# A change to a kernel

A Trainium2 kernel in raw Bass. Each change is traced through the code before it is run; then its result is given, and at the end why.

## The inputs

From the reference program:

~~~python
D_MODEL = 1024
BATCH = 1
SEQ = 256
DEPTH = 2
N_RET_HEADS = 4
RET_HEAD_DIM = 128
RET_WIDTH = N_RET_HEADS * RET_HEAD_DIM
POOL_WINDOWS = (2, 4, 8, 16)
POOL_GROUP_DIM = 128
POOL_WIDTH = len(POOL_WINDOWS) * POOL_GROUP_DIM
MIX_WIDTH = RET_WIDTH + POOL_WIDTH
IN_WIDTH = 4 * RET_WIDTH + POOL_WIDTH
CHUNK = 128
ROPE_BASE = 10000.0
CONV_WIDTH = 31
D_FF = -(-8 * D_MODEL // (3 * 256)) * 256
EPS = 1e-6
N_EVEN = (DEPTH + 1) // 2
N_ODD = DEPTH // 2
N_MIXERS = 2
CONV_WIDTH_2 = 3
HEAD_DIM = 64
N_Q_HEADS = D_MODEL // HEAD_DIM
N_KV_HEADS = 4
GROUP = N_Q_HEADS // N_KV_HEADS
WINDOW = 128
BLOCK = 128
D_FF_2 = ((8 * D_MODEL // 3 + 255) // 256) * 256
QKV_WIDTH = (N_Q_HEADS + 2 * N_KV_HEADS) * HEAD_DIM
N_CONV_LAYERS = (DEPTH + 1) // 2
N_ATTN_LAYERS = DEPTH // 2
_drawn_inputs = setup_inputs
def setup_inputs(seed=0):
    out = dict(first_inputs(seed))
    for name, value in second_inputs(seed + 1).items():
        if name != "x":
            out[name + "_2"] = value
    return out
def setup_inputs(seed=0):
    import zlib
    import numpy as np
    out = dict(_drawn_inputs(seed))
    spreads = {}
    factors = {'conv_b_pw1': 7.315,
     'conv_b_dw': 3.604,
     'conv_ln_b': 7.818,
     'conv_b_pw2': 4.713,
     'attn_q_gain_2': 5.508,
     'attn_k_gain_2': 7.588,
     'attn_sinks_2': 74.83}
    for name, (base, spread) in spreads.items():
        noise = np.random.default_rng([zlib.crc32(name.encode()), seed]).standard_normal(out[name].shape)
        drawn = base * np.exp(spread * noise) if base else spread * noise
        out[name] = __import__('jax').numpy.asarray(drawn.astype(out[name].dtype))
    for name, factor in factors.items():
        out[name] = (out[name] * factor).astype(out[name].dtype)
    return out
~~~

## The kernel

This version passes the check below. Parts that the changes do not touch are left out, as marked.

~~~python
from contextlib import ExitStack
import numpy as np
import concourse.bass as bass
from concourse import mybir
F32 = mybir.dt.float32
F32R = mybir.dt.float32r
I32 = mybir.dt.int32
ALU = mybir.AluOpType
ACT = mybir.ActivationFunctionType
AX = mybir.AxisListType
P = 128
D = 1024
T = 256
KD = D // P
FF = 2816
KF = FF // P
EPS = 1e-6
PIECE = 1024
# ... lines 19 to 44 stand in the diff
P2 = float(np.float32(np.round((TWO_PI - P1) * 2.0**17) / 2.0**17))
P3 = float(np.float32(np.round((TWO_PI - P1 - P2) * 2.0**27) / 2.0**27))
P4 = float(np.float32(TWO_PI - P1 - P2 - P3))
MAGIC = 1.5 * 2.0**23
HALF_PI = float(np.float32(np.pi / 2))
PI_IN = 3.1415925
G_QK, G_V, G_U, G_G, G_MO = 0, 64, 96, 128, 160
G_F0, G_PW1, G_PW2, G_F1 = 224, 752, 880, 944
G_CI, G_CO, G_F2 = 1472, 1664, 1728
G_Q0, G_KV, G_Q1, G_WO, G_F3 = 2256, 2288, 2320, 2352, 2416
TILES = 2944
PIECES = TILES // 8
G_FFN = (G_F0, G_F1, G_F2, G_F3)
UP_TILES = 16 * KF
def _marks():
    at = set(range(7, TILES, 8))
# ... lines 61 to 67 left out
def upto(g):
    assert g in MARKS
    return int(MARKED[g])
def stretch(ap, axis, n):
    shape = list(ap.shape)
    shape.insert(axis, n)
    return ap.unsqueeze(axis).broadcast_to(shape)
def halves(ap):
    return ap.rearrange("p (a b) -> p a b", a=2)
# ... lines 77 to 84 left out
ADD_AT = tally((i, 14 if i == 4 else 7) for i in range(8))
# ... lines 86 to 94 left out
    return KD * i + k + 1
def f_done(s, n):
    return FH_AT[s] + n + 1
UP_BANKS = (0, 1, 6, 2)
PAIRS = (0, 6, 4)
DOWN_BANKS = (3, 7, 6)
OUT_BANKS = (2, 3, 4, 5)
# ... lines 102 to 108 stand in the diff
        order += [("w", p, 0), ("w", p, 1)]
        if p < 6:
            order += [("s", p + 2, 0), ("s", p + 2, 1)]
        order.append(("v", p, 0))
        if p in (1, 2):
            order.append(("t", p + 1, 0))
    free = (0, 1, 6, 7)
    at = {key: free[n % 4] for n, key in enumerate(order)}
    before = {key: order[n - 4] if n >= 4 else None for n, key in enumerate(order)}
    return at, before
ATT_BANK, ATT_BEFORE = att_banks()
class Own:
    def __init__(self, sem):
        self.sem, self.n = sem, 0
    def mark(self, instruction):
# ... lines 124 to 130 stand in the diff
            return ctx.enter_context(nc.sbuf_tensor(name, shape, dt))
        def sem(name):
            return ctx.enter_context(nc.semaphore(name))
        raw_t = sb("raw_t", [P, RAW, CHUNK])
        hi_t = sb("hi_t", [P, RING, PIECE], F32R)
        lo_t = sb("lo_t", [P, RING, PIECE], F32R)
        h = sb("h", [P, KD, T])
        x2 = sb("x2", [P, KD, 2, T], F32R)
        f2 = sb("f2", [P, KF, 2, T], F32R)
        xh, xl, fh, fl = x2[:, :, 0, :], x2[:, :, 1, :], f2[:, :, 0, :], f2[:, :, 1, :]
        cst = sb("cst", [P, NCONST])
        col = sb("col", [P, NCOL])
        row = sb("row", [P, NROW])
        pw = sb("pw", [P, 4, P])
        one = sb("one", [P, P])
        mh = sb("mh", [P, 32])
        rbc = sb("rbc", [P, T])
        rb2 = sb("rb2", [P, T])
        ssum = sb("ssum", [P, T])
        sq = sb("sq", [P, 2, T])
        dg4 = sb("dg", [P, 4, P])
        st = sb("st", [P, 6, 2])
        ssum2 = sb("ssum2", [P, T])
        gg = sb("gg", [P, KD])
        scr = sb("scr", [P, SCR])
        banks = ctx.enter_context(nc.psum_tensor("banks", [P, 8, 512], F32))
        ident = cst[:, C_ID:C_ID + P]
        s_first, s_raw = sem("first"), [sem(f"raw{i}") for i in range(RAW)]
        s_x0, s_x1, s_cst, s_col0, s_col = sem("x0"), sem("x1"), sem("cst"), sem("col0"), sem("col")
        s_row, s_pw, s_pos, s_out = sem("row"), sem("pw"), sem("pos"), sem("out")
        s_hi, s_lo, s_tiles = sem("hi"), sem("lo"), sem("tiles")
        s_h, s_xh, s_xl, s_sq, s_ssum = sem("h"), sem("xh"), sem("xl"), sem("sq"), sem("ssum")
        s_one, s_mh, s_gg = sem("one"), sem("mh"), sem("gg")
        s_col_sums, s_mean, s_pow = sem("col_sums"), sem("mean"), sem("pow")
        s_dg, s_spread, s_rbc = sem("dg"), sem("spread"), sem("rbc")
        s_fh, s_fl = sem("fh"), sem("fl")
        dv, pl = Own(sem("dve_own")), Own(sem("pool_own"))
        def colv(name, i):
            return col[:, COLS[name] + i:COLS[name] + i + 1]
        def scratch(off, n):
            return scr[:, off:off + n]
# ... lines 172 to 180 left out
        def sync_program(e):
            e.dma_start(h[:, 0:2, :], xT[:, 0:2, :]).then_inc(s_x0, 16)
            e.dma_start(raw_t[:, 0, 0:PIECE], w[0, :, 0:PIECE]).then_inc(s_first, 16)
            e.dma_start(h[:, 2:8, :], xT[:, 2:8, :]).then_inc(s_x1, 16)
            e.dma_start(raw_t[:, 0, PIECE:CHUNK], w[0, :, PIECE:CHUNK]).then_inc(s_raw[0], 16)
            e.dma_start(col[:, FIRST_COLS:NCOL], cols[:, FIRST_COLS:NCOL]).then_inc(s_col, 16)
            load_chunk(e, 1)
            e.dma_start(cst[:, :], consts).then_inc(s_cst, 16)
            load_chunk(e, 2)
            e.dma_start(pw[:, :, :], poolw).then_inc(s_pw, 16)
# ... lines 191 to 196 stand in the diff
            e.wait_ge(s_out, 16 * KD)
        def raw_of(p):
            return raw_t[:, p // 2 % RAW, (p % 2) * PIECE:(p % 2 + 1) * PIECE]
        def arrived(e, p):
            if p == 0:
                e.wait_ge(s_first, 16)
            else:
                e.wait_ge(s_raw[p // 2 % RAW], 16 * (p // 2 // RAW + 1))
        def split_hi(e, p):
            arrived(e, p)
            if p >= RING:
                e.wait_ge(s_tiles, upto(8 * (p - RING) + 7))
            e.activation(hi_t[:, p % RING, :], raw_of(p), ACT.Copy).then_inc(s_hi, 1)
        def split_lo(e, p):
            if p >= RING:
                e.wait_ge(s_tiles, upto(8 * (p - RING) + 7))
            e.wait_ge(s_hi, p + 1)
            e.tensor_tensor(lo_t[:, p % RING, :], raw_of(p), hi_t[:, p % RING, :].bitcast(F32),
                            ALU.subtract).then_inc(s_lo, 1)
        hi_next, lo_next = [RING - 1], [RING - 1]
        def hi_to(e, c):
            while hi_next[0] < PIECES and 8 * (hi_next[0] - 4) + 3 <= c:
                split_hi(e, hi_next[0])
                hi_next[0] += 1
        def lo_to(e, c):
            while lo_next[0] < PIECES and 8 * (lo_next[0] - 3) + 3 <= c:
                split_lo(e, lo_next[0])
                lo_next[0] += 1
        def act_xh(e, i, k):
            if i:
                e.wait_ge(s_h, h_done(i, k))
            e.activation(xh[:, k, :], h[:, k, :], ACT.Copy, scale=gain(i, k)).then_inc(s_xh, 1)
        def dve_xl(e, i, k):
            e.wait_ge(s_xh, x_done(i, k))
            e.scalar_tensor_tensor(xl[:, k, :], h[:, k, :], gain(i, k), xh[:, k, :].bitcast(F32), ALU.mult,
                                   ALU.subtract).then_inc(s_xl, 1)
        def act_square(e, i, k):
            two = i == 4
            for n, (dst, by) in enumerate(((ssum, {}), (ssum2, {"scale": colv("fin_g", k)}))[:1 + two]):
                if k == 0:
                    if i and n == 0:
                        e.wait_ge(s_col_sums, i)
                    e.activation(dst[:, :], h[:, 0, :], ACT.Square, **by).then_inc(s_sq, 1)
                else:
                    add = ADD_AT[i] + (k - 1) * (1 + two) + n
                    if add >= 2:
                        e.wait_ge(s_ssum, add - 1)
                    e.activation(sq[:, add % 2, :], h[:, k, :], ACT.Square, **by).then_inc(s_sq, 1)
        def dve_square(e, i, k):
# ... lines 246 to 248 left out
            for n, dst in enumerate((ssum, ssum2)[:1 + two]):
                add = ADD_AT[i] + (k - 1) * (1 + two) + n
                if add > ADD_AT[i] + n:
                    e.wait_ge(s_ssum, add - two)
                e.wait_ge(s_sq, SQ_AT[i] + k * (1 + two) + n + 1)
                e.tensor_tensor(dst[:, :], dst[:, :], sq[:, add % 2, :], ALU.add).then_inc(s_ssum, 1)
# ... lines 255 to 259 left out
        def tile(e, g, dst, k, parts, first, last, arrives=None):
            slot, r = piece(e, g)
            c = slice(r * P, (r + 1) * P)
            if r == 0:
                e.wait_ge(s_hi, g // 8 + 1)
            if arrives:
                e.wait_ge(*arrives[0])
            e.matmul(dst, hi_t[:, slot, c], parts[:, k, 0, :], start=first, stop=False, skip_group_check=True)
            if arrives:
                e.wait_ge(*arrives[1])
            e.matmul(dst, hi_t[:, slot, c], parts[:, k, 1, :], start=False, stop=False, skip_group_check=True)
            if r == 0:
                e.wait_ge(s_lo, g // 8 + 1)
            m = e.matmul(dst, lo_t[:, slot, c], parts[:, k, 0, :], start=False, stop=last, skip_group_check=True)
            if g in MARKS:
                m.then_inc(s_tiles, 1)
        def broad_run(e, g, to, ks, parts, last_k, arrives=None):
# ... lines 277 to 287 stand in the diff
                e.wait_ge(s_lo, at)
            for j in range(n):
                slot, r = piece(e, g + j)
                m = e.matmul(banks[:, to[j], 0:T], lo_t[:, slot, r * P:(r + 1) * P], parts[:, ks[j], 0, :],
                             start=False, stop=ks[j] == last_k, skip_group_check=True)
                assert j == n - 1 or g + j not in MARKS
            if g + n - 1 in MARKS:
                m.then_inc(s_tiles, 1)
        def strip(e, g, dsts, k, first, last, arrives=None):
            slot, r = piece(e, g)
            c = slice(r * P, (r + 4) * P)
            for i in range(2):
# ... lines 300 to 302 left out
                if arrives and i == 0:
                    e.wait_ge(*arrives[0])
                e.matmul(dsts[i], xh[:, k, t], hi_t[:, slot, c], start=first, stop=False, skip_group_check=True)
                if arrives and i == 0:
                    e.wait_ge(*arrives[1])
# ... lines 308 to 311 left out
            if g + 3 in MARKS:
                m.then_inc(s_tiles, 1)
        def x_of(i, k):
            return (s_xh, x_done(i, k)), (s_xl, x_done(i, k))
        def f_of(s, n):
            return (s_fh, f_done(s, n)), (s_fl, f_done(s, n))
        def plain(e, dst, lhs, rhs, start=True, stop=True):
            return e.matmul(dst, lhs, rhs, start=start, stop=stop, skip_group_check=True)
        def pe_col_sums(e, i):
            ps = banks[:, rms_bank(i), :]
            e.wait_ge(s_ssum, squares_in(i))
            for n, sums in enumerate((ssum, ssum2)[:2 if i == 4 else 1]):
                for a in range(2):
                    m = plain(e, ps[:, 2 * n + a:2 * n + a + 1], sums[:, a * P:(a + 1) * P], one[:, 0:1])
            m.then_inc(s_col_sums, 1)
# ... lines 327 to 332 left out
        def pool_pow(e, i):
            e.wait_ge(s_mean, i + 1)
            e.tensor_tensor(st[:, 1, :], st[:, 0, :], mh[:, 0:2], ALU.pow).then_inc(s_pow, 1)
        def dve_dg(e, i):
            e.wait_ge(s_pow, i + 1)
            for n in range(4 if i == 4 else 2):
                src = st[:, 3 if i == 4 and n < 2 else 1, n % 2:n % 2 + 1]
                e.tensor_scalar(dg4[:, n, :], ident, src, None, ALU.mult).then_inc(s_dg, 1)
        def pe_spread(e, i):
            n = 4 if i == 4 else 2
            e.wait_ge(s_dg, DG_AT[i] + n)
            plain(e, banks[:, rms_bank(i), 0:n * P], one[:, :],
                  dg4[:, 0:n, :].rearrange("p a b -> p (a b)")).then_inc(s_spread, 1)
        def dve_rbc(e, i):
            e.wait_ge(s_spread, RBC_AT[i] + 1)
            e.tensor_copy(rbc[:, :], banks[:, rms_bank(i), 0:T]).then_inc(s_rbc, 1)
# ... lines 349 to 351 left out
        s_ring = [scratch(1536 + n * T, T) for n in range(2)]
        m_ring = [scratch(2048 + n * T, T) for n in range(2)]
        b_ring = [scratch(2560 + n * 512, 512) for n in range(2)]
        def pair_of(u, half):
            return banks[:, PAIRS[u % 3]:PAIRS[u % 3] + 2, half * T:(half + 1) * T]
        def pe_ffn(e, f):
# ... lines 358 to 364 stand in the diff
                for t in range(2):
                    if u == 2 and t == 0:
                        pe_col_sums(e, i)
                    broad_run(e, g0 + 16 * u + 8 * t, [PAIRS[u % 3] + t] * KD, range(KD), x2, KD - 1)
                    if u == 2 and t == 1:
                        pe_spread(e, i)
            for n in range(KD):
                if n >= 3:
                    e.wait_ge(s_h, h_done(i + 1, n - 3))
                bank, k = DOWN_BANKS[n % 3], 0
# ... lines 375 to 383 stand in the diff
            def gate(u):
                e.wait_ge(s_silu, KF * f + u + 1)
                e.tensor_tensor(m_ring[u % 2], s_ring[u % 2], t_ring[u % 3][:, T:2 * T], ALU.mult).then_inc(s_gated, 1)
            def low(u):
                e.wait_ge(s_fh, f_done(s, u))
                e.tensor_tensor(fl[:, u, :], m_ring[u % 2], fh[:, u, :].bitcast(F32), ALU.subtract).then_inc(s_fl, 1)
            def add(u):
                e.wait_ge(s_side, KF * f + u + 1)
                e.tensor_tensor(halves(t_ring[u % 3]), pair_of(u, 0), halves(b_ring[u % 2]), ALU.add).then_inc(s_up, 1)
# ... lines 393 to 399 left out
            for u in range(KF):
# ... lines 401 to 404 left out
                both = halves(t_ring[u % 3])
                e.wait_ge(s_up, KF * f + u + 1)
                e.tensor_tensor(both, both, stretch(rbc[:, :], 1, 2), ALU.mult).then_inc(s_scaled, 1)
# ... lines 408 to 415 left out
            for n in range(KD):
                c = g0 + UP_TILES + KF * (n + 1)
                lo_to(e, c)
                e.wait_ge(s_tiles, upto(c - 1))
# ... lines 420 to 422 left out
                e.tensor_tensor(h[:, n, :], ps[:, T:2 * T], h[:, n, :], ALU.add).then_inc(s_h, 1)
# ... lines 424 to 430 left out
        def act_ffn(e, f):
            i, g0, s = 2 * f + 1, G_FFN[f], 2 * f + 1
            def high(u):
                e.wait_ge(s_gated, KF * f + u + 1)
                e.activation(fh[:, u, :], m_ring[u % 2], ACT.Copy).then_inc(s_fh, 1)
            def side(u):
                e.wait_ge(s_tiles, upto(g0 + 16 * max(u, 1) + 15))
                if u >= 2:
                    e.wait_ge(s_up, KF * f + u - 1)
                e.activation(halves(b_ring[u % 2]), pair_of(u, 1), ACT.Copy).then_inc(s_side, 1)
# ... lines 441 to 470 left out
        def pe_out_block(e, s, g0, n_outer, order, j, n):
            dst = banks[:, OUT_BANKS[j // 2], (j % 2) * T:(j % 2 + 1) * T]
# ... lines 473 to 481 left out
        def dve_out(e, s, g0, n_outer, bias=None):
# ... lines 483 to 487 left out
            for pair in range(4):
# ... lines 489 to 492 left out
                if bias is None:
                    both = h[:, 2 * pair:2 * pair + 2, :]
# ... lines 495 to 664 left out
        def act_retention(e):
# ... lines 666 to 682 left out
            for half in range(2):
                e.wait_ge(s_pp, half + 1)
                for a in range(2):
                    gi = 2 * half + a
                    e.activation(fh[:, 4 + gi, :], banks[:, 6 + half, a * T:(a + 1) * T], ACT.Copy,
                                 scale=colv("pool_s", gi)).then_inc(s_fh, 1)
# ... lines 689 to 696 left out
        def dve_retention(e):
# ... lines 698 to 747 left out
            for half in range(2):
                e.wait_ge(s_fh, f_done(0, 2 * half + 1))
                for a in range(2):
                    gi = 2 * half + a
                    e.scalar_tensor_tensor(fl[:, 4 + gi, :], banks[:, 6 + half, a * T:(a + 1) * T], colv("pool_s", gi),
                                           fh[:, 4 + gi, :].bitcast(F32), ALU.mult, ALU.subtract).then_inc(s_fl, 1)
            for pr in range(2):
                lo_to(e, G_MO + 4 + 8 * pr)
                e.wait_ge(s_mu, pr + 1)
                both = oT[:, 2 * pr:2 * pr + 2, :]
                e.scalar_tensor_tensor(both, halves(banks[:, pr, :]), -1.0 / P, both, ALU.mult, ALU.add).then_inc(s_d, 1)
            lo_to(e, G_MO + 20)
            e.wait_ge(s_var, 1)
            e.tensor_scalar(gst[:, 0:8], banks[:, 6, 0:8], 1.0 / P, EPS, ALU.mult, ALU.add).then_inc(s_gmean, 1)
# ... lines 762 to 767 left out
            def low(hd):
                e.wait_ge(s_fh, f_done(0, 4 + hd))
                e.tensor_tensor(fl[:, hd, :], oT[:, hd, :], fh[:, hd, :].bitcast(F32), ALU.subtract).then_inc(s_fl, 1)
            for pr in range(2):
                e.wait_ge(s_gsp, pr + 1)
                e.wait_ge(s_osq, pr + 1)
                both = oT[:, 2 * pr:2 * pr + 2, :]
# ... lines 775 to 783 left out
        def pool_retention(e):
# ... lines 785 to 787 left out
            at = 0
            e.wait_ge(s_cst, 16)
            for gi in range(4):
                e.wait_ge(s_u, gi // 2 + 1)
                cur = up[:, gi, :]
                for s in range(gi + 1):
                    sh = 1 << s
                    low = 2 * sh - 1
                    dst = wide[at % 2]
                    if read[at % 2]:
                        e.wait_ge(s_y, read[at % 2])
                    e.wait_ge(pl.sem, pl.n)
                    pl.mark(e.tensor_tensor(dst[:, low:UPW], cur[:, low:UPW], cur[:, low - sh:UPW - sh], ALU.add))
                    read[at % 2] = 0
                    cur = dst
                    at += 1
                e.wait_ge(pl.sem, pl.n)
                e.tensor_tensor(cur[:, 16:32], cur[:, 16:32], cst[:, C_COR + 16 * gi:C_COR + 16 * gi + 16],
                                ALU.mult).then_inc(s_win, 1)
# ... lines 807 to 973 stand in the diff
        US = 8 + T
        su_r = [scratch(n * US, US) for n in range(2)]
        S0 = 2 * US
        sb_r = [scratch(S0 + n * T, T) for n in range(2)]
        sc_r = [scratch(S0 + 2 * T + n * T, T) for n in range(2)]
        sy_r = [scratch(S0 + 4 * T + n * T, T) for n in range(2)]
# ... lines 980 to 1001 left out
        def pe_short_spread(e):
            e.wait_ge(s_dg, DG_AT[4] + 4)
            plain(e, banks[:, RMS_BANK, :], one[:, :], dg4[:, :, :].rearrange("p a b -> p (a b)")).then_inc(s_spread, 1)
        def short_c(u):
            return G_CI + max(24 * (u // 2) + (16, 24)[u % 2], 48)
        def act_short(e):
            for u in range(16):
                j = u // 2
                hi_to(e, short_c(u))
                if u % 2 == 0:
# ... lines 1012 to 1014 left out
                    e.activation(sy_r[j % 2], su_r[j % 2][:, 6:6 + T], ACT.Copy, scale=colv("w_c3", j)).then_inc(s_stap, 1)
                else:
                    hi_to(e, short_c(u) + 3)
                    e.wait_ge(s_sgate, j + 1)
                    e.activation(fh[:, j, :], sc_r[j % 2], ACT.Copy).then_inc(s_fh, 1)
        def dve_short(e):
# ... lines 1021 to 1028 left out
            e.tensor_tensor(rb2[:, :], rbc[:, :], rbc[:, :], ALU.mult).then_inc(s_rbc, 1)
            e.wait_ge(s_rbc, RBC_AT[4] + 1)
            for u in range(16):
# ... lines 1032 to 1036 left out
                if u % 2 == 0:
# ... lines 1038 to 1043 left out
                    y, ub = sy_r[j % 2], su_r[j % 2]
                    e.wait_ge(s_stap, j + 1)
                    n = dv.mark(e.scalar_tensor_tensor(y, ub[:, 7:7 + T], colv("w_c3", 8 + j), y, ALU.mult, ALU.add))
                    e.wait_ge(dv.sem, n)
                    e.scalar_tensor_tensor(y, ub[:, 8:8 + T], colv("w_c3", 16 + j), y, ALU.mult, ALU.add).then_inc(s_sy, 1)
# ... lines 1049 to 1113 left out
        def pe_project(e, g0, dst, i, middle=None):
# ... lines 1115 to 1208 left out
        def act_attention(e):
            def q_square(c, a):
                src = qn[:, a, c * 512:(c + 1) * 512]
# ... lines 1212 to 1226 left out
            for half in range(2):
                e.wait_ge(s_tk, half + 1)
                e.activation(kT[:, 2 * half:2 * half + 2, :], halves(banks[:, 5 + half, :]), ACT.Copy,
                             scale=colv("k_g", 0)).then_inc(s_kT, 1)
# ... lines 1231 to 1256 left out
        def dve_attention(e):
# ... lines 1258 to 1266 left out
            def q_normed(c, a):
                src, r = heads(qn[:, a, c * 512:(c + 1) * 512]), r2[:, 16 * a:16 * a + 16]
# ... lines 1269 to 1435 left out
def kernel(**inputs):
# ... lines 1437 to 1469 left out
    parts += [flat(mixed(tiles(c_in[:, 0:1024]), tiles(c_in[:, 2048:3072]), tiles(c_in[:, 1024:2048]))),
              outer(a["conv_w_out_2"][0], range(8), N_SHORT)]
    parts += ffn(gu2[0][:, 0:2816], gu2[0][:, 2816:], a["ffn_w_down_2"][0])
    parts += [flat(strips(qkv[:, 0:512])), flat(strips(qkv[:, 1024:1536])), flat(strips(qkv[:, 512:1024])), outer(a["attn_w_o_2"][0], range(8), N_ATT)]
    parts += ffn(gu2[1][:, 0:2816], gu2[1][:, 2816:], a["ffn_w_down_2"][1])
    w = _np.concatenate(parts, axis=1)
# ... lines 1476 to 1487 stand in the diff
    rows = _np.ascontiguousarray(_np.broadcast_to(a["attn_sinks_2"], (128, NROW)))
    pos = _np.ascontiguousarray(_np.broadcast_to(a["positions"].reshape(1, 256), (128, 256)))
    xT = _np.ascontiguousarray(a["x"][0].T.reshape(8, 128, 256).transpose(1, 0, 2))
    poolw = _np.ascontiguousarray(a["pool_w"][0].transpose(1, 0, 2))
    c = _np.zeros((128, NCONST), _np.float32)
    c[:, C_ID:C_ID + 128] = _np.eye(128)
    i = _np.arange(128)[:, None]
    j = _np.arange(256)[None, :]
    for hd in range(4):
        lg = _np.log1p(-(2.0 ** (-5.0 - hd)))
        c[:, C_DEC + 256 * hd:C_DEC + 256 * hd + 256] = _np.where(
            j >= i, _np.exp(lg * _np.maximum(j - i, 0)), 0.0) * 128.0 ** -0.5
    dist = i + 128 - j
    far = _np.where((dist >= 0) & (dist < 128), -dist, -1e33)
    c[:, C_NEG:C_NEG + 384] = _np.concatenate([far[:, 128:256], far], axis=1)
# ... lines 1503 to 1514 stand in the diff
~~~

## The check

Each version is built for the chip and then run in the instruction-level simulator with its race detector on. The run must end, and the outputs must be finite and agree with the reference within bounds. A version can fail by a data race, a semaphore race, a deadlock, NaN or inf, wrong values, a read of memory that it has not written, or a refusal by the build. The simulator fills memory that was never written with NaN and refuses most reads of bytes that still belong to an earlier tile. The race detector takes semaphore waits and drains, with what follows from them, as order. Queue order serves between TensorE's matmuls and transposes, except in the row-tile case below; on another engine it does not order a compute instruction's write after an earlier compute instruction's read, whatever the distance. It also counts as data races, when nothing orders them, two engines on one PSUM bank and 32-partition quadrant, reads included; two matmuls from different row tiles of one tiling mode into one bank and quadrant; and two Pool instructions in which different Q7 cores both read or both write the same 16 partitions, the cores being counted from each operand's start partition. A wait on an engine's compute instruction covers its earlier compute instructions. Most reads of SBUF or PSUM bytes last written under another tensor's name are refused, padding included.

## Change 1, to the kernel above

~~~diff
--- before.py
+++ after.py
@@ -19,26 +19,24 @@
 CHUNK = 2 * PIECE
 RAW = 3
 RING = 6
-SCR = 12032
-TAPS = (13, 13, 13, 13, 13, 13, 16, 18)
+SCR = 12288
 WIDE = 2
 WARM_START = 14
 N_RET = 5
 N_CONF = 4
 N_SHORT = 4
 N_ATT = 6
-DIAGS = 24
 COLS = {}
 _at = 0
 for _name, _n in (("mix_g", 16), ("inv", 1), ("sgn", 1), ("ffn_g", 16), ("fin_g", 8), ("ret_g", 4), ("pool_s", 4), ("b_pw1", 16),
-                  ("w_dw", 31 * 8), ("b_dw", 8), ("ln_g", 8), ("ln_b", 8), ("b_pw2", 8), ("w_c3", 24),
+                  ("w_dw", 256), ("b_dw", 8), ("ln_g", 8), ("ln_b", 8), ("b_pw2", 8), ("w_c3", 24),
                   ("mix2_g", 16), ("ffn2_g", 16), ("q_g", 1), ("k_g", 1)):
     COLS[_name] = _at
     _at += _n
 NCOL = _at
 FIRST_COLS = 18
-C_ID, C_DEC, C_NEG, C_COR = 0, 128, 128 + 1024, 1536
-NCONST = 1600
+C_ID, C_DEC, C_NEG, C_COR, C_MASK = 0, 128, 128 + 1024, 1536, 1600
+NCONST = 1632
 NROW = 16
 TWO_PI = 2.0 * np.pi
 P1 = 6.28125
@@ -102,7 +100,7 @@
 SHORT_BANKS = (0, 1, 6, 2, 3, 4)
 RMS_BANK = 7
 def rms_bank(i):
-    return 2 if i % 2 else RMS_BANK
+    return 2 if i % 2 or i == 2 else RMS_BANK
 def att_banks():
     order = []
     for p in range(8):
@@ -124,7 +122,7 @@
         instruction.then_inc(self.sem, 1)
         self.n += 1
         return self.n
-def model_kernel(nc, w, poolw, xT, pos, cols, rows, consts, out):
+def model_kernel(nc, w, poolw, xT, pos, cols, rows, consts, shifts, out):
     ctx = ExitStack()
     with ctx:
         def sb(name, shape, dt=F32):
@@ -191,6 +189,8 @@
             e.dma_start(row[:, :], rows).then_inc(s_row, 16)
             for c in range(RAW, w.shape[0]):
                 load_chunk(e, c)
+                if 0 <= c - G_PW1 // 16 - 5 < KD:
+                    load_stack(e, c - G_PW1 // 16 - 5)
             for n in range(KD):
                 e.wait_ge(s_h, h_done(8, n))
                 e.dma_start(out[:, n, :], h[:, n, :]).then_inc(s_out, 16)
@@ -277,11 +277,11 @@
             n, at = len(to), g // 8 + 1
             if g % 8 == 0:
                 e.wait_ge(s_hi, at)
-            if arrives:
-                e.wait_ge(*arrives[0])
-                e.wait_ge(*arrives[1])
             for j in range(n):
                 slot, r = piece(e, g + j)
+                if arrives and (j == 0 or ks[j] != ks[j - 1]):
+                    e.wait_ge(*arrives(ks[j])[0])
+                    e.wait_ge(*arrives(ks[j])[1])
                 e.matmul(halves(banks[:, to[j], :]), hi_t[:, slot, r * P:(r + 1) * P], parts[:, ks[j], :, :],
                          start=ks[j] == 0, stop=False, skip_group_check=True)
             if g % 8 == 0:
@@ -358,7 +358,7 @@
             i, g0, s = 2 * f + 1, G_FFN[f], 2 * f + 1
             for k in range(KD):
                 both = [PAIRS[v] + t for v in range(WIDE) for t in range(2)]
-                broad_run(e, g0 + 4 * k, both, [k] * 4, x2, KD - 1, x_of(i, k))
+                broad_run(e, g0 + 4 * k, both, [k] * 4, x2, KD - 1, lambda k: x_of(i, k))
             for u in range(WIDE, KF):
                 if u >= len(PAIRS):
                     e.wait_ge(s_up, KF * f + u - len(PAIRS) + 1)
@@ -375,9 +375,8 @@
                 while k < KF:
                     g = g0 + UP_TILES + KF * n + k
                     to = min(KF, k + 8 - g % 8)
-                    if n == 0 and to == KF:
-                        to = max(k, KF - 2) if k < KF - 2 else k + 1
-                    broad_run(e, g, [bank] * (to - k), range(k, to), f2, KF - 1, f_of(s, to - 1) if n == 0 else None)
+                    broad_run(e, g, [bank] * (to - k), range(k, to), f2, KF - 1,
+                              (lambda k: f_of(s, k)) if n == 0 else None)
                     k = to
         def dve_ffn(e, f):
             i, g0, s = 2 * f + 1, G_FFN[f], 2 * f + 1
@@ -807,167 +806,261 @@
                 read[(at - 1) % 2] = gi + 1
             e.wait_ge(s_gmean, 1)
             e.tensor_tensor(gst[:, 8:16], gst[:, 0:8], mh[:, 0:8], ALU.pow).then_inc(s_gpow, 1)
-        UC = 32 + T
-        u_r = [scratch(n * UC, UC) for n in range(3)]
-        C0 = 3 * UC
+        US_C, NU = 288, 3
+        u_r = [scratch(n * US_C, US_C) for n in range(NU)]
+        C0 = NU * US_C
         ct_r = [scratch(C0 + n * 512, 512) for n in range(2)]
         cs_r = [scratch(C0 + 1024 + n * T, T) for n in range(2)]
         C1 = C0 + 1024 + 2 * T
         dw = scratch(C1, 8 * T).rearrange("p (a b) -> p a b", a=8)
         C2 = C1 + 8 * T
-        acc2 = [scratch(C2 + n * T, T) for n in range(2)]
-        C3 = C2 + 2 * T
-        dsq = scratch(C3, 8 * T).rearrange("p (a b) -> p a b", a=8)
-        C4 = C3 + 8 * T
-        dgr = [scratch(C4 + n * P, P) for n in range(DIAGS)]
-        assert C4 + DIAGS * P <= SCR
-        TAP_BANKS, MU_BANK, VAR_BANK = (3, 4), 5, 6
-        DIAG_AT = [sum(TAPS[:u]) for u in range(KD + 1)]
-        s_cpad, s_cup, s_sig, s_cu, s_diag, s_tap = sem("cpad"), sem("cup"), sem("sig"), sem("cu"), sem("diag"), sem("tap")
-        s_dw, s_cmu, s_cen, s_csq, s_cfold, s_cvar = sem("dw"), sem("cmu"), sem("cen"), sem("csq"), sem("cfold"), sem("cvar")
+        NQ = 4
+        dsq = scratch(C2, NQ * T).rearrange("p (a b) -> p a b", a=NQ)
+        sum_q = scratch(C2 + NQ * T, T)
+        C3 = C2 + (NQ + 1) * T
+        NS = 3
+        stack = [scratch(C3 + n * 4 * US_C, 4 * US_C) for n in range(NS)]
+        C4 = C3 + NS * 4 * US_C
+        diags = [scratch(C4 + n * PIECE, PIECE).rearrange("p (a b c) -> p a b c", a=4, b=8) for n in range(NS)]
+        assert C4 + NS * PIECE <= SCR
+        cb = pw[:, :, :].rearrange("p a b -> p (a b)")
+        shift, sum_d = ssum2[:, :], rb2[:, :]
+        mask = cst[:, C_MASK:C_MASK + 32]
+        CPAIRS = (0, 6, 4)
+        CONV_BANKS, STAT_BANK, NORM_BANK = (3, 2), 6, 7
+        s_cpad, s_cside, s_cup, s_cscaled, s_sig = sem("cpad"), sem("cside"), sem("cup"), sem("cscaled"), sem("sig")
+        s_cu, s_diag, s_conv, s_dw = sem("cu"), sem("diag"), sem("conv"), sem("dw")
+        s_stack = [sem(f"stack{n}") for n in range(NS)]
+        s_cpart, s_shift, s_csq, s_sums, s_cstat = sem("cpart"), sem("shift"), sem("csq"), sem("sums"), sem("cstat")
         s_cmean, s_cpow, s_cdg, s_csp, s_cn, s_cz = sem("cmean"), sem("cpow"), sem("cdg"), sem("csp"), sem("cn"), sem("cz")
+        s_cen, s_run, s_kept = sem("cen"), sem("run"), sem("kept")
+        def c_pair(u, half):
+            return banks[:, CPAIRS[u % 3]:CPAIRS[u % 3] + 2, half * T:(half + 1) * T]
+        def load_stack(e, u):
+            e.wait_ge(s_cu, u + 1)
+            by_row = bass.AP(shifts, u * 32 * 4 * US_C, [[US_C, 4], [4 * US_C, 32], [1, US_C]])
+            e.dma_start(by_row, u_r[u % NU]).then_inc(s_kept, 16)
+            if u >= NS:
+                e.wait_ge(s_conv, u - NS + 1)
+            e.wait_ge(s_kept, 16 * (u + 1))
+            again = bass.AP(shifts, u * 32 * 4 * US_C, [[1, 4], [4 * US_C, 32], [1, 4 * US_C - 3]])
+            e.dma_start(stack[u % NS][:, 0:4 * US_C - 3], again).then_inc(s_stack[u % NS], 16)
         def pe_conformer(e):
             for u in range(KD):
-                if u >= len(UP_BANKS):
-                    e.wait_ge(s_cup, u - len(UP_BANKS) + 1)
+                if u >= len(CPAIRS):
+                    e.wait_ge(s_cup, u - len(CPAIRS) + 1)
+                if u == 1:
+                    pe_col_sums(e, 2)
+                if u == 2:
+                    pe_spread(e, 2)
                 for t in range(2):
-                    for k in range(KD):
-                        c = 16 * u + 8 * t + k
-                        if c == 10:
-                            pe_col_sums(e, 2)
-                        if c == 20:
-                            pe_spread(e, 2)
-                        tile(e, G_PW1 + c, banks[:, UP_BANKS[u % 4], t * T:(t + 1) * T], k, x2, k == 0, k == KD - 1,
-                             x_of(2, k) if c < KD else None)
-                if u >= 2:
-                    pe_conv_mean(e, u - 2)
-                if u >= 1:
-                    pe_taps(e, u - 1)
-            pe_conv_mean(e, 6)
-            pe_taps(e, 7)
-            pe_conv_mean(e, 7)
-            ps = banks[:, VAR_BANK, :]
-            for j in range(4):
-                e.wait_ge(s_csq, j // 2 + 1)
-                for a in range(2):
-                    plain(e, ps[:, a:a + 1], dsq[:, j, a * P:(a + 1) * P], one[:, 0:1], j == 0 and a == 0, False)
-            e.wait_ge(s_cfold, 1)
-            for a in range(2):
-                m = plain(e, ps[:, a:a + 1], dsq[:, 4, a * P:(a + 1) * P], one[:, 0:1], False, True)
-            m.then_inc(s_cvar, 1)
-            e.wait_ge(s_cdg, 2)
-            plain(e, banks[:, RMS_BANK, 0:T], one[:, :], dg4[:, 0:2, :].rearrange("p a b -> p (a b)")).then_inc(s_csp, 1)
+                    broad_run(e, G_PW1 + 16 * u + 8 * t, [CPAIRS[u % 3] + t] * KD, range(KD), x2, KD - 1,
+                              (lambda k: x_of(2, k)) if u == 0 and t == 0 else None)
+                if u == 3:
+                    pe_conv(e, 0)
+                    pe_conv(e, 1)
+                if u == 5:
+                    e.wait_ge(s_dw, 2)
+                    plain(e, banks[:, CONV_BANKS[1], 0:T], one[:, :], dw[:, 0, :], True, False)
+                    plain(e, banks[:, CONV_BANKS[1], 0:T], one[:, :], dw[:, 1, :], False, True).then_inc(s_cpart, 1)
+                    pe_conv(e, 2)
+                    e.wait_ge(s_shift, 1)
+                    pe_conv(e, 3)
+            for u in range(4, KD):
+                pe_conv(e, u)
+            ps = banks[:, STAT_BANK, :]
+            e.wait_ge(s_sums, 2)
+            pe_stat(e, ps[:, 0:2], sum_d, True, False)
+            pe_stat(e, ps[:, 2:4], sum_q, False, False)
+            e.wait_ge(s_dw, KD)
+            pe_stat(e, ps[:, 0:2], dw[:, 7, :], False, True)
+            e.wait_ge(s_csq, 7)
+            pe_stat(e, ps[:, 2:4], dsq[:, 7 % NQ, :], False, True).then_inc(s_cstat, 1)
+            ps = banks[:, NORM_BANK, :]
+            for n in range(2):
+                e.wait_ge(s_cdg, n + 1)
+                plain(e, ps[:, n * T:(n + 1) * T], one[:, :],
+                      dg4[:, 2 * n:2 * n + 2, :].rearrange("p a b -> p (a b)")).then_inc(s_csp, 1)
             pe_out_blocks(e, 2, G_PW2, N_CONF, range(KD), 0, 8 * N_CONF)
             pe_out_rest(e, 2, G_PW2, N_CONF, range(KD))
-        def pe_taps(e, u):
+        def pe_stat(e, dst, src, start, stop):
+            for a in range(2):
+                m = plain(e, dst[:, a:a + 1], src[:, a * P:(a + 1) * P], one[:, 0:1], start and a == 0, stop)
+            return m
+        def pe_conv(e, u):
+            e.wait_ge(s_diag, u + 1)
+            e.wait_ge(s_stack[u % NS], 16 * (u // NS + 1))
             if u >= 2:
                 e.wait_ge(s_dw, u - 1)
-            e.wait_ge(s_cu, u + 1)
-            ub, ps = u_r[u % 3], banks[:, TAP_BANKS[u % 2], :]
-            for k in range(TAPS[u]):
-                e.wait_ge(s_diag, DIAG_AT[u] + k + 1)
-                plain(e, ps[:, 0:T], dgr[(DIAG_AT[u] + k) % DIAGS], ub[:, 2 + k:2 + k + T], k == 0,
-                      k == TAPS[u] - 1).then_inc(s_tap, 1)
-        def pe_conv_mean(e, u):
-            e.wait_ge(s_dw, u + 1)
-            m = plain(e, banks[:, MU_BANK, 0:T], one[:, :], dw[:, u, :], u == 0, u == KD - 1)
-            if u == KD - 1:
-                m.then_inc(s_cmu, 1)
+            for m in range(8):
+                for g in range(4):
+                    out_g = banks[32 * g:32 * g + 32, CONV_BANKS[u % 2], 0:T]
+                    last = plain(e, out_g, diags[u % NS][:, g, m, :], stack[u % NS][:, g * US_C + 4 * m:g * US_C + 4 * m + T], m == 0, m == 7)
+            last.then_inc(s_conv, 1)
         def act_conformer(e):
+            def squares(first, n):
+                if first == 0:
+                    e.wait_ge(s_cen, 1)
+                else:
+                    e.wait_ge(s_dw, first + 1)
+                if first >= NQ:
+                    e.wait_ge(s_run, 2 * max(1, first - NQ))
+                e.activation(dsq[:, first % NQ:first % NQ + n, :], dw[:, first:first + n, :], ACT.Square).then_inc(s_csq, 1)
             for u in range(KD):
-                c = G_PW1 + max(16 * (u + 1), 20)
+                c = G_PW1 + 16 * (u + 1)
                 hi_to(e, c)
-                e.wait_ge(s_cup, u + 1)
+                e.wait_ge(s_tiles, upto(c - 1))
+                if u:
+                    e.wait_ge(s_cup, u)
+                e.activation(halves(cb), c_pair(u, 1), ACT.Copy).then_inc(s_cside, 1)
+                hi_to(e, c + 3)
+                for v in ((), (0, 1))[u == 1] if u < 2 else (u,):
+                    e.wait_ge(s_cscaled, v + 1)
+                    if v >= 2:
+                        e.wait_ge(s_cu, v - 1)
+                    e.activation(cs_r[v % 2], ct_r[v % 2][:, T:2 * T], ACT.Sigmoid,
+                                 bias=colv("b_pw1", 8 + v)).then_inc(s_sig, 1)
+                if u == 5:
+                    hi_to(e, c + 11)
+                    squares(0, 2)
+                    squares(2, 1)
+                    squares(3, 1)
+            hi_to(e, G_PW2)
+            for u in range(4, KD):
+                squares(u, 1)
+            e.activation(cs_r[0][:, 0:1], cs_r[0][:, 0:1], ACT.Silu)
+            e.wait_ge(s_cstat, 1)
+            for j in range(KD):
+                if j == 4:
+                    hi_to(e, G_PW2 + 20)
+                e.wait_ge(s_cn, j + 1)
+                if j >= NQ:
+                    e.wait_ge(s_fl, f_done(2, j - NQ))
+                e.activation(dsq[:, j % NQ, :], dw[:, j, :], ACT.Silu, scale=colv("ln_g", j),
+                             bias=colv("ln_b", j)).then_inc(s_cz, 1)
+                e.wait_ge(s_cz, j + 1)
+                e.activation(fh[:, j, :], dsq[:, j % NQ, :], ACT.Copy).then_inc(s_fh, 1)
+        def dve_conformer(e):
+            def add(u):
+                e.wait_ge(s_cside, u + 1)
                 if u >= 2:
                     e.wait_ge(s_cu, u - 1)
-                e.activation(cs_r[u % 2], ct_r[u % 2][:, T:2 * T], ACT.Sigmoid, bias=colv("b_pw1", 8 + u)).then_inc(s_sig, 1)
-                for k in range(TAPS[u]):
-                    n = DIAG_AT[u] + k
-                    if n >= DIAGS:
-                        e.wait_ge(s_tap, n - DIAGS + 1)
-                    e.activation(dgr[n % DIAGS], ident, ACT.Copy, scale=colv("w_dw", 8 * k + u)).then_inc(s_diag, 1)
-            hi_to(e, G_PW2)
-            for a in range(4):
-                e.wait_ge(s_cen, a + 1)
-                e.activation(dsq[:, 2 * a:2 * a + 2, :], dw[:, 2 * a:2 * a + 2, :], ACT.Square).then_inc(s_csq, 1)
-            e.wait_ge(s_cvar, 1)
-            for a in range(4):
-                if a == 2:
-                    hi_to(e, G_PW2 + 20)
-                for j in (2 * a, 2 * a + 1):
-                    e.wait_ge(s_cn, a + 1)
-                    e.activation(dsq[:, j, :], dw[:, j, :], ACT.Silu, scale=colv("ln_g", j),
-                                 bias=colv("ln_b", j)).then_inc(s_cz, 1)
-                    e.wait_ge(s_cz, j + 1)
-                    e.activation(fh[:, j, :], dsq[:, j, :], ACT.Copy).then_inc(s_fh, 1)
-        def dve_conformer(e):
-            lo_to(e, G_PW1 + 10)
+                e.tensor_tensor(halves(ct_r[u % 2]), c_pair(u, 0), halves(cb), ALU.add).then_inc(s_cup, 1)
+            def scale(u):
+                both = halves(ct_r[u % 2])
+                e.wait_ge(s_cup, u + 1)
+                e.tensor_tensor(both, both, stretch(rbc[:, :], 1, 2), ALU.mult).then_inc(s_cscaled, 1)
+            def glu(u):
+                e.wait_ge(s_cpad, 1)
+                e.wait_ge(s_sig, u + 1)
+                e.wait_ge(s_cscaled, u + 1)
+                if u >= NU:
+                    e.wait_ge(s_kept, 16 * (u - NU + 1))
+                e.scalar_tensor_tensor(u_r[u % NU][:, 30:30 + T], ct_r[u % 2][:, 0:T], colv("b_pw1", u), cs_r[u % 2],
+                                       ALU.add, ALU.mult).then_inc(s_cu, 1)
+            def diagonals(u):
+                if u >= NS:
+                    e.wait_ge(s_conv, u - NS + 1)
+                by_tap = col[:, COLS["w_dw"] + 32 * u:COLS["w_dw"] + 32 * u + 32]
+                e.tensor_tensor(diags[u % NS].rearrange("p a b c -> p (a b) c"), stretch(mask, 1, 32), stretch(by_tap, 2, 32),
+                                ALU.mult).then_inc(s_diag, 1)
+            def take(u):
+                ps = banks[:, CONV_BANKS[u % 2], 0:T]
+                e.wait_ge(s_conv, u + 1)
+                if u < 2:
+                    e.tensor_scalar(dw[:, u, :], ps, colv("b_dw", u), None, ALU.add).then_inc(s_dw, 1)
+                else:
+                    e.scalar_tensor_tensor(dw[:, u, :], ps, colv("b_dw", u), shift, ALU.add, ALU.subtract).then_inc(s_dw, 1)
+            def gather(u, at, last=False):
+                e.wait_ge(s_dw, u + 1)
+                n = [e.tensor_tensor(sum_d, sum_d, dw[:, u, :], ALU.add)]
+                e.wait_ge(s_csq, at)
+                n.append(e.tensor_tensor(sum_q, sum_q, dsq[:, u % NQ, :], ALU.add))
+                for m in n:
+                    m.then_inc(s_sums if last else s_run, 1)
+            lo_to(e, G_PW1 + 16)
             dve_mean(e, 2)
+            add(0)
             dve_dg(e, 2)
-            lo_to(e, G_PW1 + 20)
+            diagonals(0)
+            lo_to(e, G_PW1 + 32)
+            add(1)
             dve_rbc(e, 2)
-            for u in range(KD):
-                c = G_PW1 + max(16 * (u + 1), 20)
+            scale(0)
+            scale(1)
+            diagonals(1)
+            glu(0)
+            glu(1)
+            for u in range(2, KD):
+                c = G_PW1 + 16 * (u + 1)
                 lo_to(e, c)
-                e.wait_ge(s_tiles, upto(G_PW1 + 16 * u + 15))
-                e.tensor_tensor(halves(ct_r[u % 2]), halves(banks[:, UP_BANKS[u % 4], :]), stretch(rbc[:, :], 1, 2),
-                                ALU.mult).then_inc(s_cup, 1)
-                if u >= 1:
-                    dve_chains(e, u - 1)
-                e.wait_ge(s_sig, u + 1)
-                if u == 0:
-                    e.wait_ge(s_cpad, 3)
-                if u >= 3:
-                    e.wait_ge(s_tap, DIAG_AT[u - 2])
-                e.scalar_tensor_tensor(u_r[u % 3][:, 32:UC], ct_r[u % 2][:, 0:T], colv("b_pw1", u), cs_r[u % 2], ALU.add,
-                                       ALU.mult).then_inc(s_cu, 1)
+                add(u)
+                scale(u)
+                lo_to(e, c + 3)
+                glu(u)
+                if u not in (5, 7):
+                    diagonals(u)
+                if u == 3:
+                    take(0)
+                    take(1)
+                if u == 5:
+                    e.wait_ge(s_cpart, 1)
+                    e.tensor_scalar(shift, banks[:, CONV_BANKS[1], 0:T], 1.0 / (2 * P), None, ALU.mult).then_inc(s_shift, 1)
+                    e.wait_ge(s_shift, 1)
+                    e.tensor_tensor(dw[:, 0:2, :], dw[:, 0:2, :], stretch(shift, 1, 2), ALU.subtract).then_inc(s_cen, 1)
+                    lo_to(e, c + 11)
+                    e.wait_ge(s_cen, 1)
+                    e.tensor_tensor(sum_d, dw[:, 0, :], dw[:, 1, :], ALU.add).then_inc(s_run, 1)
+                    e.wait_ge(s_csq, 1)
+                    e.tensor_tensor(sum_q, dsq[:, 0, :], dsq[:, 1, :], ALU.add).then_inc(s_run, 1)
+                    take(2)
+                    diagonals(5)
+                    take(3)
+                    for v in (2, 3):
+                        e.wait_ge(s_run, 2 * (v - 1))
+                        gather(v, v)
             lo_to(e, G_PW2)
-            dve_chains(e, KD - 1)
-            e.wait_ge(s_cmu, 1)
-            for a in range(4):
-                both = dw[:, 2 * a:2 * a + 2, :]
-                e.scalar_tensor_tensor(both, stretch(banks[:, MU_BANK, 0:T], 1, 2), -1.0 / D, both, ALU.mult,
-                                       ALU.add).then_inc(s_cen, 1)
-            e.wait_ge(s_csq, 4)
-            n = dv.mark(e.tensor_tensor(dsq[:, 4:6, :], dsq[:, 4:6, :], dsq[:, 6:8, :], ALU.add))
+            for u in range(4, KD - 1):
+                take(u)
+                if u == 4:
+                    diagonals(7)
+                e.wait_ge(s_run, 2 * (u - 1))
+                gather(u, u, u == KD - 2)
+            take(KD - 1)
+            ps = banks[:, STAT_BANK, :]
+            e.wait_ge(s_cstat, 1)
+            n = dv.mark(e.tensor_scalar(st[:, 2:4, :], ps[:, 0:4].rearrange("p (a b) -> p a b", a=2), 1.0 / D, None, ALU.mult))
             e.wait_ge(dv.sem, n)
-            e.tensor_tensor(dsq[:, 4, :], dsq[:, 4, :], dsq[:, 5, :], ALU.add).then_inc(s_cfold, 1)
-            e.wait_ge(s_cvar, 1)
-            e.tensor_scalar(st[:, 0, :], banks[:, VAR_BANK, 0:2], 1.0 / D, EPS, ALU.mult, ALU.add).then_inc(s_cmean, 1)
+            n = dv.mark(e.tensor_tensor(st[:, 4, :], st[:, 2, :], st[:, 2, :], ALU.mult))
+            e.wait_ge(dv.sem, n)
+            e.scalar_tensor_tensor(st[:, 0, :], st[:, 3, :], EPS, st[:, 4, :], ALU.add, ALU.subtract).then_inc(s_cmean, 1)
             e.wait_ge(s_cpow, 1)
-            for n in range(2):
-                e.tensor_scalar(dg4[:, n, :], ident, st[:, 1, n:n + 1], None, ALU.mult).then_inc(s_cdg, 1)
-            e.wait_ge(s_csp, 1)
-            for a in range(4):
-                both = dw[:, 2 * a:2 * a + 2, :]
-                e.tensor_tensor(both, stretch(banks[:, RMS_BANK, 0:T], 1, 2), both, ALU.mult).then_inc(s_cn, 1)
-                if a == 2:
+            n = dv.mark(e.tensor_tensor(st[:, 5, :], st[:, 2, :], st[:, 1, :], ALU.mult))
+            for a in range(2):
+                m = e.tensor_scalar(dg4[:, a, :], ident, st[:, 1, a:a + 1], None, ALU.mult)
+            m.then_inc(s_cdg, 1)
+            e.wait_ge(dv.sem, n)
+            for a in range(2):
+                m = e.tensor_scalar(dg4[:, 2 + a, :], ident, st[:, 5, a:a + 1], None, ALU.mult)
+            m.then_inc(s_cdg, 1)
+            ps = banks[:, NORM_BANK, :]
+            for j in range(KD):
+                if j == 4:
                     lo_to(e, G_PW2 + 20)
-                for j in (2 * a, 2 * a + 1):
-                    e.wait_ge(s_fh, f_done(2, j))
-                    e.tensor_tensor(fl[:, j, :], dsq[:, j, :], fh[:, j, :].bitcast(F32), ALU.subtract).then_inc(s_fl, 1)
-        def dve_chains(e, u):
-            ub = u_r[u % 3]
-            acc, last = [dw[:, u, :], acc2[u % 2]], [0, 0]
-            e.wait_ge(s_cu, u + 1)
-            for n, k in enumerate(range(TAPS[u], 31)):
-                src, wk = ub[:, 2 + k:2 + k + T], colv("w_dw", 8 * k + u)
-                if n == 0:
-                    last[0] = dv.mark(e.tensor_scalar(acc[0], src, wk, colv("b_dw", u), ALU.mult, ALU.add))
-                elif n == 1:
-                    last[1] = dv.mark(e.tensor_scalar(acc[1], src, wk, None, ALU.mult))
-                else:
-                    e.wait_ge(dv.sem, last[n % 2])
-                    last[n % 2] = dv.mark(e.scalar_tensor_tensor(acc[n % 2], src, wk, acc[n % 2], ALU.mult, ALU.add))
-            e.wait_ge(dv.sem, max(last))
-            n = dv.mark(e.tensor_tensor(acc[0], acc[0], acc[1], ALU.add))
-            e.wait_ge(dv.sem, n)
-            e.wait_ge(s_tap, DIAG_AT[u + 1])
-            e.tensor_tensor(dw[:, u, :], banks[:, TAP_BANKS[u % 2], 0:T], dw[:, u, :], ALU.add).then_inc(s_dw, 1)
+                e.wait_ge(s_csp, 1)
+                n = dv.mark(e.tensor_tensor(dw[:, j, :], ps[:, 0:T], dw[:, j, :], ALU.mult))
+                e.wait_ge(s_csp, 2)
+                e.wait_ge(dv.sem, n)
+                e.tensor_tensor(dw[:, j, :], dw[:, j, :], ps[:, T:2 * T], ALU.subtract).then_inc(s_cn, 1)
+                if j:
+                    low(e, j - 1)
+            low(e, KD - 1)
+        def low(e, j):
+            e.wait_ge(s_fh, f_done(2, j))
+            e.tensor_tensor(fl[:, j, :], dsq[:, j % NQ, :], fh[:, j, :].bitcast(F32), ALU.subtract).then_inc(s_fl, 1)
         def pool_conformer(e):
             e.wait_ge(s_fl, f_done(1, KF - 1))
-            for n in range(3):
-                e.memset(u_r[n][:, 0:32], 0.0).then_inc(s_cpad, 1)
+            e.memset(scr[:, 0:NU * US_C], 0.0).then_inc(s_cpad, 1)
             pool_pow(e, 2)
             e.wait_ge(s_cmean, 1)
             e.tensor_tensor(st[:, 1, :], st[:, 0, :], mh[:, 0:2], ALU.pow).then_inc(s_cpow, 1)
@@ -1476,12 +1569,14 @@
     w = _np.ascontiguousarray(w.reshape(128, -1, CHUNK).transpose(1, 0, 2))
     def column(v):
         return _np.asarray(v).reshape(-1, 128).T
+    taps = _np.concatenate([a["conv_w_dw"][0], _np.zeros((1, 1024), _np.float32)])
+    taps = taps.reshape(8, 4, 8, 4, 32).transpose(1, 4, 2, 3, 0).reshape(128, 256)
     f = _np.float32(10000.0) ** (-_np.arange(64, dtype=_np.float32) / _np.float32(64))
     inv = _np.concatenate([f, f])[:, None]
     sgn = _np.where(_np.arange(128) < 64, -1.0, 1.0).astype(_np.float32)[:, None]
     cols = _np.ascontiguousarray(_np.concatenate([
         column(a["mixer_norm_g"]), inv, sgn, column(a["ffn_norm_g"]), column(a["final_norm_g"]), column(a["ret_norm_g"]),
-        column(a["pool_scale"]), column(a["conv_b_pw1"]), column(a["conv_w_dw"][0]), column(a["conv_b_dw"]),
+        column(a["pool_scale"]), column(a["conv_b_pw1"]), taps, column(a["conv_b_dw"]),
         column(a["conv_ln_g"]), column(a["conv_ln_b"]), column(a["conv_b_pw2"]), column(a["conv_w_2"][0]),
         column(a["norm_mixer_2"]), column(a["norm_ffn_2"]),
         _np.tile(a["attn_q_gain_2"].T, (2, 1)), _np.tile(a["attn_k_gain_2"].T, (2, 1))], axis=1))
@@ -1503,12 +1598,14 @@
     for g in range(4):
         wnd = 2 << g
         c[:, C_COR + 16 * g:C_COR + 16 * g + 16] = wnd / _np.minimum(_np.arange(16) + 1, wnd)
+    c[:, C_MASK:C_MASK + 32] = _np.tile(_np.eye(32), (4, 1))
     nc = _bacc.Bacc("TRN2", target_bir_lowering=False, num_devices=1)
     arrays = {"w": w, "poolw": poolw, "xT": xT, "pos": pos, "cols": cols, "rows": rows, "consts": c}
     aps = [nc.dram_tensor(n, v.shape, _mybir.dt.from_np(v.dtype), kind="ExternalInput").ap()
            for n, v in arrays.items()]
     out = nc.dram_tensor("out", (128, 8, 256), _mybir.dt.float32, kind="ExternalOutput").ap()
-    model_kernel(nc, *aps, out)
+    shifts = nc.dram_tensor("shifts", (8, 32, 4, 288), _mybir.dt.float32, kind="Internal")
+    model_kernel(nc, *aps, shifts, out)
     r = _run(nc, [arrays], core_ids=[0])
     got = _np.asarray(r.results[0]["out"])
     return _np.ascontiguousarray(got.transpose(1, 0, 2).reshape(1024, 256).T)[None]
~~~

### Trace

1. Hunks in order.
- Constants: `SCR` 12288, `w_dw` 256 columns, `C_MASK`, `NCONST` 1632.
- `rms_bank(2)` becomes bank 2.
- `model_kernel` takes a DRAM tensor `shifts`.
- `sync_program` calls `load_stack` after chunks 52 to 59 (`G_PW1 // 16` = 47).
- `broad_run` takes `arrives` as a function of k, and `pe_ffn` passes lambdas.
- The conformer is rewritten: new scratch (`u_r`, `ct_r`, `cs_r`, `dw`, `dsq`, `sum_q`, `stack`, `diags`), borrowed buffers (`cb` in `pw`, `shift` in `ssum2`, `sum_d` in `rb2`), banks 0, 1, 4 to 7 for pairs, 3 and 2 for convolution, 6 for statistics, 7 for the norm.
- Host: tap layout, mask, Internal `shifts`.

2. Space in bytes per partition. Raw, hi and lo make 73728; h 8192, x2 16384, f2 45056 bring 143360. cst is 6528, col 412 x 4 = 1648, row 64, pw 2048, one 512, mh 128, rbc/rb2/ssum 3072, sq 2048, dg 2048, st 48, ssum2 1024, gg 32: 162560. scr adds 49152: 211712, against about 208 KiB = 212992. Lines 172 to 180 are left out. Inside scr: C0 = 864, C1 = 2400, C2 = 4448, C3 = 5728, C4 = 9184, end 12256 <= 12288. It fits on the printed lines.

3. Convolution layout. `by_row` stores u_r partition 32g+c at `shifts[u][c][g]`; `again` reads from offset s with length 1149, ending at 3 + 1149 = 1152. So stack partition 32s+c, column 288g+x, holds u_r[32g+c][x+s]. The PE reads up to 864 + 28 + 256 = 1148 columns, within 1149. Are unwritten bytes read? Pool zeroes `scr[:, 0:864]` and `glu` waits on `s_cpad` before writing columns 30 to 285, so columns 286 and 287 are zero. The tap transpose (s, c, u, g, m) gives column 32u+8g+m with tap 4m+s, as the diagonals expect; tap 31 is zero. The values match a 31-tap causal convolution.

4. DMA reuse. `load_stack(u)` waits `s_cu` u+1, writes DRAM, waits `s_kept` 16(u+1), then reads back. For u = 3 it waits `s_conv` 1 before slot 0 is rewritten, and conv(0) had waited `s_stack[0]` 16. `glu(3)` waits `s_kept` 16 before overwriting u_r[0]. These orders close.

5. Does the sync queue stall the weights? Chunk 52 needs pieces 98 and 99 split; `lo_to` to 784 reaches piece 100, before glu(0). Chunk 53 needs piece 101, reached by `lo_to(800)` at u = 2. conv(0) and conv(1) come after u = 3 on PE, needing stacks 0 and 1 after those chunks. At u = 5 ACT goes to 859, piece 111, in chunk 55, which follows load_stack(2); that needs only s_cu 3. load_stack(3) waits s_conv 1, already available. No cycle appears.

6. Convolution PSUM. Each g writes its own 32-partition quadrant with all 128 rows, so row tiles do not differ, and `start` at m = 0 clears one quadrant. Bank 2 was last read by `dve_rbc(2)`; conv(1) waits `s_diag` 2, issued later on DVE. The partial mean in bank 2 waits `s_dw` 2, after take(1). conv(3) waits `s_shift` 1, issued by the read of that mean. Closed.

7. Pair banks. u = 3 reuses banks 0 and 1 after `s_cup` 1; add(0) follows ACT's `s_cside`, so both readers finished. Last trips: u = 7 uses banks 6 and 7; statistics in 6 wait `s_sums` 2, which gather(6) posts after add(7). Closed.

8. Counters of the running sums. Initial sums give `s_run` 2, gathers 2 to 5 bring 4, 6, 8, 10; gather(6) waits 10 and posts `s_sums`. `s_csq`: the first pair gives 1, then squares(v) gives v, so gather(v, v) and the PE's 7 agree. squares(7) reuses slot 3 after `s_run` 6, which is gather(3). Closed.

9. Statistics bits. Only the first `pe_stat` matmul has start; columns 1 to 3 then find clear bits and overwrite, as the Trainium skill's PSUM page says for matmuls without the first flag. The closing matmuls accumulate. Variance plus EPS is `st[3] + EPS - st[4]`; shifting by the common value leaves the normalised result unchanged.

10. Normalisation. PE:
`e.wait_ge(s_cdg, n + 1)` then `plain(e, ps[:, n * T:(n + 1) * T], ...).then_inc(s_csp, 1)`, with ps = bank 7. n = 0 writes columns 0 to 255, n = 1 columns 256 to 511: 512 fp32, one bank.
DVE, j = 0: `e.wait_ge(s_csp, 1)`, then `e.tensor_tensor(dw[:, j, :], ps[:, 0:T], dw[:, j, :], ALU.mult)`, and only afterwards `e.wait_ge(s_csp, 2)`.
Does anything keep PE's second matmul away from that read? It needs `s_cdg` 2, which DVE posts with the `dg4[:, 2 + a, :]` writes, before the multiply is issued. PE waits on nothing that the multiply increments: `dv.mark` goes to DVE's own semaphore. In the other direction DVE has waited only for `s_csp` 1, the first matmul. So the second matmul's write and the j = 0 multiply's read touch bank 7 on all four quadrants with no edge either way. The columns are disjoint, yet the Trainium skill's PSUM page counts the collision by bank and quadrant, not address, and the check includes reads.

11. Could the later trips hide it? From j = 1 on DVE has passed `s_csp` 2, so those reads are ordered; only j = 0 is exposed. `lo_to` is called at j = 4 and supplies nothing before j = 0. The gap stays open.

12. Remaining places. dsq reuse in the SiLU waits `s_fl` f_done(2, j-4); `cb` rewrites wait `s_cup`; FFN arrivals per k are waited before each k's matmuls. These close. Forecast: the split wait on bank 7 leaves a PE write and a VectorE read in one bank unordered on every schedule, and the race detector should report it. No earlier fault was found in the build or in deadlock.

Verdict before the run: it fails with a data race (chance of passing: 5 in 100).

### Result

The version failed with a data race.

~~~text
PsumBankConflict: PSUM bank conflict (core 0): DVE READ(banks) and the earlier PE WRITE(banks) both use PSUM bank 7, partitions 0-31, and nothing orders them: the earlier instruction is PE instruction #2259 and engine DVE is only synchronized with PE instructions through #2258.
Prior Instruction I-8831 :  PE Matmult wait:S[cdg]>=2 out=[dt.float32@banks_set+3840:[[4096, 128], [1, 256]]] in=[dt.float32@dg_set+256:[[512, 128], [1, 256]], dt.float32@one_set:[[128, 128], [1, 128]]] start_tensor_calc=True stop_tensor_calc=True tile_size=(128, 128) tile_position=(0, 0)  update:S[csp]++1
Current Instruction I-4080 : DVE TensorTensor wait:S[csp]>=1 out=[dt.float32@scr_set+2400:[[12288, 128], [1, 256]]] in=[dt.float32@banks_set+3584:[[4096, 128], [1, 256]], dt.float32@scr_set+2400:[[12288, 128], [1, 256]]] op=AluOpType.mult  update:S[dve_own]++1
~~~

## Trying a fix

Step 10 names this fault: bank 7, partitions 0-31, is written by Matmult I-8831, behind `S[cdg]>=2`, while TensorTensor I-4080, behind `S[csp]>=1`, reads it. DVE is synchronized only through PE #2258, not #2259. The j = 0 multiply must wait for both `s_csp` posts.

~~~diff
--- before.py
+++ after.py
@@ -1048,7 +1048,6 @@
                 if j == 4:
                     lo_to(e, G_PW2 + 20)
-                e.wait_ge(s_csp, 1)
+                e.wait_ge(s_csp, 2)
                 n = dv.mark(e.tensor_tensor(dw[:, j, :], ps[:, 0:T], dw[:, j, :], ALU.mult))
-                e.wait_ge(s_csp, 2)
                 e.wait_ge(dv.sem, n)
                 e.tensor_tensor(dw[:, j, :], dw[:, j, :], ps[:, T:2 * T], ALU.subtract).then_inc(s_cn, 1)
~~~

Count 2 on `s_csp` puts both PE writes before every DVE read of bank 7. No cycle arises: DVE posts both `s_cdg` increments before the loop, and PE needs nothing from it in between. Increments, values and space stay the same. The statistics, convolution and pair banks recount as ordered. The remaining risk is a second fault hidden behind this one, in the output projection or in left-out lines that reuse scratch and borrowed buffers. Chance of passing: 82 in 100.

The patched version passed the check.

The pass confirms that waiting for both posts of `s_csp` ends the conflict in the simulator; the patched version was not run on a chip. The patch cures the fault. It gives up overlap of the first multiply with the second matmul. "must wait for both" is too strong: a second bank would also do. "every DVE read of bank 7" holds only in this loop; `add(7)` reads it before those writes.

## Why change 1 failed

The deciding rule is in the check and the Trainium skill's PSUM page: a TensorE write and a VectorE read conflict by bank and quadrant, so disjoint columns give no protection. Before the change one matmul wrote the norm factors into this bank with a single `s_csp` post, and DVE waited for that post before it read them.

A chip would be exposed too: the PSUM page reports `PSUM_COLLISION` and wrong data when such accesses overlap in time. Whether they overlap in time here was not run.

The trace in hindsight. Steps 10 and 11 hold and decided the case. Step 10 counted the hazard by bank, and step 11 limits the exposure to j = 0.

The patched version keeps the stacks, convolution, running sums and scratch layout, so its pass bears out, for the check, the conclusions of steps 2 to 9 that they build and run without a fault. That includes the space sum. The FFN closing in step 12 rested partly on left-out lines, and the patched version passes with the same code. The trace named no second fault, and none showed.

To carry over. When two matmuls into one PSUM bank post separate counts, check that each read of the first result by another engine is ordered with the second matmul, one way or the other: the read waits for that matmul, or that matmul waits for the read. Otherwise the two results must lie in different banks or in different quadrants; disjoint columns do not separate them.
